# A change to a kernel

A Trainium2 kernel in raw Bass. Each change is traced through the code before it is run; then its result is given, and at the end why.

## The inputs

From the reference program:

~~~python
D_MODEL = 1024
BATCH = 1
SEQ = 1024
DEPTH = 1
DEC_BATCH = 8
DEC_SEQ = 4
PAST_LEN = 8192
PAGE_SIZE = 128
D_MIX = D_MODEL
D_POOL = D_MIX // 4
POOL_WINDOWS = (2, 4, 8, 16)
N_POOL_GROUPS = len(POOL_WINDOWS)
POOL_GW = D_POOL // N_POOL_GROUPS
POOL_BUF = max(POOL_WINDOWS) - 1
D_SSM = D_MIX - D_POOL
SSM_HEADDIM = 64
SSM_HEADS = D_SSM // SSM_HEADDIM
SSM_GROUPS = 2
SSM_HPG = SSM_HEADS // SSM_GROUPS
SSM_STATE = 128
CONV_W = 4
CONV_DIM = D_SSM + 2 * SSM_GROUPS * SSM_STATE
CHUNK = 128
D_IN = D_POOL + D_SSM + CONV_DIM + SSM_HEADS
N_MEM = 256
MEM_HEADS = 4
MEM_HD = D_MODEL // MEM_HEADS
D_FF = 2816
EPS = 1e-6
kernel_name = 'hybrid_pool_ssd_macaron_decode_step'
~~~

The reference program's inputs, by name, type and shape:

~~~text
x_prompt: float32 [1, 1024, 1024]
x_sample: float32 [8, 4, 1024]
mem_prompt: float32 [1, 256, 1024]
cache_mem_k: float32 [1, 8, 256, 4, 256]
cache_mem_v: float32 [1, 8, 256, 4, 256]
state_pool: float32 [1, 8, 15, 256]
state_conv: float32 [1, 8, 3, 1280]
state_ssm: float32 [1, 8, 12, 64, 128]
g_ffn1: float32 [1, 1024]
w1_gate: float32 [1, 1024, 2816]
w1_up: float32 [1, 1024, 2816]
w1_down: float32 [1, 2816, 1024]
g_mix: float32 [1, 1024]
w_in: float32 [1, 1024, 2316]
conv_w: float32 [1, 4, 1280]
conv_b: float32 [1, 1280]
dt_bias: float32 [1, 12]
a_log: float32 [1, 12]
d_skip: float32 [1, 12]
ssm_norm: float32 [1, 768]
w_pool: float32 [1, 4, 64, 64]
pool_scale: float32 [1, 256]
w_out: float32 [1, 1024, 1024]
g_mem: float32 [1, 1024]
w_mem_k: float32 [1, 1024, 1024]
w_mem_v: float32 [1, 1024, 1024]
g_xq: float32 [1, 1024]
w_xq: float32 [1, 1024, 1024]
w_xo: float32 [1, 1024, 1024]
g_ffn2: float32 [1, 1024]
w2_gate: float32 [1, 1024, 2816]
w2_up: float32 [1, 1024, 2816]
w2_down: float32 [1, 2816, 1024]
g_final: float32 [1024]
~~~

## The kernel

This version passes the check below. Parts that the changes do not touch are left out, as marked.

~~~python
from contextlib import ExitStack
import concourse.bass as bass
from concourse import mybir
F32 = mybir.dt.float32
F32R = mybir.dt.float32r
I32 = mybir.dt.int32
ALU = mybir.AluOpType
ACT = mybir.ActivationFunctionType
AX = mybir.AxisListType
P = 128
D = 1024
KT = D // P
SEQ = 1024
# ... lines 14 to 16 left out
T = SEQ + NS
# ... lines 18 to 24 left out
D_POOL, D_SSM, CONV_DIM, HEADS, HD, ST = 256, 768, 1280, 12, 64, 128
HG = HEADS // 2
CH = SEQ // P
Y_MID = (1, 3, 5)
YT = D_SSM // P
# ... lines 30 to 38 left out
U_F1, U_IN, U_MEM, U_KV, U_OUT, U_XQ, U_XO, U_F2 = 0, 66, 84, 86, 102, 110, 118, 126
# ... lines 40 to 44 left out
def wait(eng, sem, value):
    if not (isinstance(value, int) and value <= 0):
        eng.wait_ge(sem, value)
def cols(n):
    return slice(n * TN, (n + 1) * TN)
def bc(ap, shape):
    return ap.to_broadcast(shape)
def build(nc, A, O):
    ctx = ExitStack()
    with ctx:
# ... lines 55 to 130 left out
        xs = sb("xs", "MID", 4 * T * 4, [P, YT, T])
# ... lines 132 to 146 left out
        xdt_s = hh("xdt_s", [NS, HEADS, HD])
        xde_s = hh("xde_s", [NS, HEADS, HD])
# ... lines 149 to 151 left out
        ytok = hh("ytok", [NS, HEADS * HD])
        dsk = sb("dsk", "HH", 0, [P, YT, HD])
        xdt = [sb("xdt0", "HH", 7168, [P, HEADS, HD]), sb("xdt1", "HH", 4096, [P, HEADS, HD])]
        btok = [sb("btok0", "HH", 22528, [P, 2, P]), sb("btok1", "HH", 2048, [P, 2, P])]
        sm = [sb("sm0", "HH", 23552, [P, 2, P]), sb("sm1", "HH", 3072, [P, 2, P])]
        xde = [sb("xde0", "HL", 20736, [P, HEADS, HD]), sb("xde1", "RB", 0, [P, HEADS, HD])]
        dec = [sb("dec0", "HH", 10240, [P, HEADS, P]), sb("dec1", "HH", 24576, [P, HEADS, P]),
               sb("dec2", "HL", 8448, [P, HEADS, P])]
        eacsT = sb("eacsT", "HH", 28672, [CH * HEADS, P])
        cea = [sb("cea0", "HH", 16384, [P, HEADS, P]), sb("cea1", "HL", 14592, [P, HEADS, P])]
        hT = sb("hT", "HH", 30720, [P, HEADS * HD])
# ... lines 163 to 165 left out
        yb = sb("yb", "HH", 4096, [P, 3 * HD])
        hc = sb("hc", "HL", 0, [P, HEADS * HD])
# ... lines 168 to 179 left out
        acs = hl("acs", [P, CH, HEADS])
# ... lines 181 to 186 left out
        acsT = hl("acsT", [CH * HEADS, P])
        ser = [sb(f"ser{i}", "HH", 10240 + 448 * i, [P, NTT, HEADS]) for i in range(7)]
        dtab = sb("dtab", "HH", 10240 + 3584, [NS, HEADS, HD])
# ... lines 190 to 208 left out
        bank = [ctx.enter_context(nc.psum_tensor(f"bank{i}", [P, 512], F32)) for i in range(8)]
        x_spill = nc.dram_tensor("x_spill", [P, KT, T], F32).ap()
        kT_spill = nc.dram_tensor("kT_spill", [P, KT, NMEM], F32).ap()
        acs_row = nc.dram_tensor("acs_row", [CH * HEADS, P], F32).ap()
        eacs_row = nc.dram_tensor("eacs_row", [CH * HEADS, P], F32).ap()
# ... lines 214 to 229 left out
        dve_c = sem("dve_c")
# ... lines 231 to 249 left out
        wg_ready, xd_ready, yd_ready, yo_ready, st_ready, yc_done, hc_ready, h_upd, yt_ready, y_ev, g_done = (
            sem("wg_ready"), sem("xd_ready"), sem("yd_ready"), sem("yo_ready"), sem("st_ready"), sem("yc_done"),
            sem("hc_ready"), sem("h_upd"), sem("yt_ready"), sem("y_ev"), sem("g_done"))
        s_hout = sem("s_hout")
        acs_c, c_ready, xe_ready, h0_sc, c_sum = (sem("acs_c"), sem("c_ready"), sem("xe_ready"),
# ... lines 255 to 275 left out
        wv = {n: kview(n) for n in ("w1_gate", "w1_up", "w1_down", "w2_gate", "w2_up", "w2_down", "w_in", "w_out",
# ... lines 277 to 283 left out
        def chunk(q):
            ch, M = (8, NS) if q == 0 else (q - 1, P)
            return ch, M, slice(ch * P, ch * P + M)
# ... lines 287 to 306 left out
        def slot_of(w):
            return 2 + (w - U_KV) % 4 if U_KV <= w < U_OUT else w % 6
# ... lines 309 to 312 left out
        def x_bank(half):
            return bank[(4, 5, 7)[half % 3]]
        block = ctx.enter_context(nc.Block())
        def wait_slot(eng, w, i):
            if isinstance(i, int):
                w, i = w + 6 * i, 0
                if U_KV <= w < U_OUT:
# ... lines 320 to 325 left out
                if U_OUT <= w < U_OUT + 6:
                    k = w - U_OUT
# ... lines 328 to 335 left out
                if U_OUT <= w < U_F2:
                    group, second = divmod((w - U_OUT) // 2, 2)
# ... lines 338 to 349 left out
        def _(eng):
            def unit(u, src, i=None):
                w = u if i is None else u + 6 * i
                wait(eng, w_ready, w - 1)
                dst = raws[ring(u)][:, :].rearrange("p (a b) -> p a b", a=src.shape[1])
                eng.dma_start(dst, src).then_inc(w_dma[ring(u)], 16)
# ... lines 356 to 364 left out
            def ffn_unit(u0, name, i, j):
                kind = ("gate", "up", "gate", "up", "down", "down")[j]
                view = wv[f"{name}_{kind}"]
# ... lines 368 to 372 left out
                unit(u0 + j, src, i)
# ... lines 374 to 399 left out
            for k in range(4):
                unit(U_IN + k, wv["w_in"][:, :, IN_BLOCKS[k] * P:(IN_BLOCKS[k] + 1) * P])
# ... lines 402 to 404 left out
            eng.dma_start(wdt[:, :, :], wv["w_in"][:, :, 2304:2316]).then_inc(s_wdt, 16)
# ... lines 406 to 413 left out
            for k in range(4, 6):
                unit(U_IN + k, wv["w_in"][:, :, IN_BLOCKS[k] * P:(IN_BLOCKS[k] + 1) * P])
# ... lines 416 to 419 left out
            def tail_out(m):
                eng.wait_ge(tail_c, m + 1)
                s = m % 2
                if m < 10:
                    c = slice(m * P, (m + 1) * P)
# ... lines 425 to 427 left out
                else:
                    c = slice((m - 10) * P, (m - 9) * P)
# ... lines 430 to 433 left out
            unit(U_IN + 6, wv["w_in"][:, :, IN_BLOCKS[6] * P:(IN_BLOCKS[6] + 1) * P])
            for k in range(7, 18):
                unit(U_IN + k, wv["w_in"][:, :, IN_BLOCKS[k] * P:(IN_BLOCKS[k] + 1) * P])
# ... lines 437 to 440 left out
            for t in range(2):
                unit(U_MEM + t, mp[:, t:t + 1, :])
            tail_out(10)
            tail_out(11)
            def kv_unit(j):
                half, k = j // 4 % 2, j % 4 * 2
                unit(U_KV + j, wv[("w_mem_k", "w_mem_v")[j // 8]][:, k:k + 2, 512 * half:512 * half + 512])
# ... lines 448 to 455 left out
            def dec_load(q_):
                eng.dma_start(dec[(q_ - 1) % 3][:, :, :].rearrange("p h l -> p (h l)"),
                              acs_row.rearrange("r l -> (r l)")[HEADS * P * (q_ - 1):HEADS * P * q_].partition_broadcast(P))\
                   .then_inc(s_x[(q_ - 1) % 3], 16)
            def cea_load(q_):
                eng.dma_start(cea[q_ % 2][:, :, :].rearrange("p h l -> p (h l)"),
# ... lines 462 to 486 left out
            for k in range(2):
                unit(U_OUT + k, wv["w_out"][:, :, k * P:(k + 1) * P])
            eng.wait_ge(s_h0n, YT)
            eng.dma_start(h0_out[:, 0:4 * YT, :], h0[:, 0:4, :, :].rearrange("p b j n -> p (b j) n")).then_inc(s_h0[0], 16)
            eng.wait_ge(s_x[4], 48)
            eng.wait_ge(yo_ready, NB)
            eng.wait_ge(s_ktout, 64)
            dec_load(1)
            dec_load(2)
            kv_out(3)
            for j in range(YT):
                eng.wait_ge(s_h0n, YT + j + 1)
                eng.dma_start(h0_out.rearrange("p (b j) n -> p b j n", j=YT)[:, 4:8, j, :], h0[:, 4:8, j, :])\
                   .then_inc(s_h0o, 16)
                if j == 1:
# ... lines 502 to 521 stand in the diff
            eng.wait_ge(c_sum, CH + 1)
            eng.dma_start(x[:, 0:YT, cols(2)], x_spill[:, 0:YT, cols(2)]).then_inc(s_back[2], 16)
            for k in (6, 7):
                unit(U_OUT + k, wv["w_out"][:, :, k * P:(k + 1) * P])
            eng.wait_ge(po_lo, NT)
            eng.dma_start(x[:, YT:KT, :], x_spill[:, YT:KT, :]).then_inc(s_brow, 16)
            for k in range(4):
                unit(U_XQ + k, wv["w_xq"][:, :, k * P:(k + 1) * P])
            for n in range(NT):
                eng.wait_ge(f_x, 24 * CHUNKS + 12 + 4 * (n + 1))
                eng.dma_start(x_spill[:, :, cols(n)], x[:, :, cols(n)]).then_inc(s_spill, 16)
            for k in range(4, 8):
                unit(U_XQ + k, wv["w_xq"][:, :, k * P:(k + 1) * P])
# ... lines 535 to 544 left out
            for k in range(4):
                unit(U_XO + k, wv["w_xo"][:, :, k * P:(k + 1) * P])
# ... lines 547 to 558 left out
            for k in range(4, 6):
                unit(U_XO + k, wv["w_xo"][:, :, k * P:(k + 1) * P])
# ... lines 561 to 564 left out
            for k in (6, 7):
                unit(U_XO + k, wv["w_xo"][:, :, k * P:(k + 1) * P])
# ... lines 567 to 585 left out
        def _(eng):
# ... lines 587 to 625 left out
            xh = xb[:, 0:D_SSM].rearrange("p (h d) -> p h d", d=HD)
            eng.wait_ge(t1_ev, 2)
            eng.tensor_tensor(xdt_s[:, :, :], xh, bc(dt_[0:NS, 8, :].unsqueeze(2), [NS, HEADS, HD]), ALU.mult).then_inc(xd_ready, 1)
            eng.tensor_tensor(xde_s[:, :, :], xh, bc(dedt[0:NS, 8, :].unsqueeze(2), [NS, HEADS, HD]), ALU.mult).then_inc(xd_ready, 1)
            link(eng.memset(cm[:, :, :], 0.0))
            eng.tensor_copy(cm[:, :, :].rearrange("p g (b x) -> p g b x", b=NB)[:, :, :, 0:SL],
                            bcT[:, 2:4, SEQ:T].rearrange("p g (b t) -> p g b t", b=NB)).then_inc(s_mask, 1)
            for b in range(NB):
                eng.wait_ge(s_h0t, 2 * b + 2)
                eng.tensor_tensor(h0[:, b, :, :], h0[:, b, :, :], bc(ea_s[:, :, NS + b].unsqueeze(2), [P, YT, ST]), ALU.mult)\
                   .then_inc(h0_sc, 1)
            eng.wait_ge(y_ev, 1)
            smp = slice(SEQ, T)
            eng.tensor_tensor(xs[:, :, smp], xs[:, :, smp], z[:, :, smp], ALU.mult).then_inc(g_done, 1)
            def end_weight(q_):
                eng.wait_ge(xd_ready, 2 + q_)
                wait(eng, st_ready, q_ - 2)
                if q_ == 1:
# ... lines 644 to 649 stand in the diff
                a = z[:, :, chunk(q_)[2]]
                eng.wait_ge(r_sq, 11 + q_ + 1)
                link(eng.tensor_tensor(a[:, 0:3, :], a[:, 0:3, :], a[:, 3:6, :], ALU.add))
                link(eng.tensor_tensor(a[:, 0, :], a[:, 0, :], a[:, 1, :], ALU.add))
                eng.tensor_tensor(a[:, 0, :], a[:, 0, :], a[:, 2, :], ALU.add).then_inc(g_done, 1)
            end_weight(1)
            end_weight(2)
            for q_ in range(2, CH + 1):
                eng.wait_ge(h_upd, q_ - 1)
                eng.tensor_tensor(hc[:, :].rearrange("p (h d) -> p h d", d=HD),
                                  hT[:, :].rearrange("p (h d) -> p h d", d=HD),
                                  bc(cd[:, q_ - 1, :].unsqueeze(2), [P, HEADS, HD]), ALU.mult).then_inc(hc_ready, 1)
                if q_ < CH:
                    end_weight(q_ + 1)
            add_squares(CH - 1)
            add_squares(CH)
# ... lines 666 to 688 left out
        def _(eng):
            c = [0]
            def hi_unit(u0, j, i):
                w = u0 + j
                if isinstance(i, int) and w + 6 * i >= U_END:
                    return
                wait_slot(eng, w, i)
                eng.wait_ge(w_dma[ring(w)], 48 * i + ring_count(w))
                eng.activation(w_hi[:, slot_of(w), :], raws[ring(w)][:, :], ACT.Copy).then_inc(w_hid, 1)
            def hi_pair(w):
                hi_unit(w, 0, 0)
                hi_unit(w, 1, 0)
# ... lines 701 to 704 left out
            def norm_sq(v, n, src):
                wait(eng, n_st, stat_index(v, n))
# ... lines 707 to 710 left out
            def x_evac(t):
                M = P if t < 8 else NS
# ... lines 713 to 715 left out
            def r_square(t):
                M = P if t < 8 else NS
                wait(eng, r_sq, t)
# ... lines 719 to 721 left out
            def ffn_turn(f, i, t):
# ... lines 723 to 727 left out
                wait(eng, f_d, 264 * f + 24 * i - 24 + 8 * (n + 1))
                eng.activation(mid_hi[:, stage, cols(n)], prod[:, t % 2, :], ACT.Copy).then_inc(f_mh, 1)
            def ffn(u0, f, i):
                for t in range(6):
                    ffn_turn(f, i, t)
                    if t == 0:
                        hi_unit(u0, 4, i)
                        hi_unit(u0, 5, i)
                    if t >= 4:
                        hi_unit(u0, 2 * t - 2, i)
                        hi_unit(u0, 2 * t - 1, i)
            def ffn_last_split(u0, f, v, base_, g):
# ... lines 740 to 745 left out
                for t in range(4):
                    ffn_turn(f, i, t)
                    if t == 0:
                        hi_unit(u0, 4, i)
                        hi_unit(u0, 5, i)
                split(0)
                ffn_turn(f, i, 4)
                hi_unit(u0, 6, i)
                hi_unit(u0, 7, i)
                ffn_turn(f, i, 5)
                hi_unit(u0, 8, i)
                hi_unit(u0, 9, i)
                split(1)
                split(2)
            def ffn_last_rows(u0, f, base_):
                i = CHUNKS - 1
                for t in range(4):
                    ffn_turn(f, i, t)
                    if t == 0:
                        hi_unit(u0, 4, i)
                        hi_unit(u0, 5, i)
# ... lines 767 to 788 left out
            hi_unit(U_F1, 0, 0)
            for k in range(4):
                norm_hi(0, k, x, G1)
            hi_unit(U_F1, 1, 0)
# ... lines 793 to 797 left out
            hi_unit(U_F1, 2, 0)
            r_square(1)
            hi_unit(U_F1, 3, 0)
# ... lines 801 to 812 left out
            hi_unit(U_F1, 4, 0)
            hi_unit(U_F1, 5, 0)
# ... lines 815 to 829 left out
            for t in (4, 5):
                ffn_turn(0, 0, t)
                hi_unit(U_F1, 2 * t - 2, 0)
                hi_unit(U_F1, 2 * t - 1, 0)
# ... lines 834 to 846 left out
            def conv_tap(m):
                pc = pre[m % 2]
                ps = pc[:, 3 + SEQ:].rearrange("p (b t) -> p b t", t=7)
                d = xs[:, m, :] if m < 6 else bcT[:, m - 6, :]
# ... lines 851 to 857 left out
            for pair in range(9):
# ... lines 859 to 875 left out
                for n in range(NT):
# ... lines 877 to 888 left out
                    if n == 1 and 1 <= pair <= 5:
                        for m in (2 * pair - 2, 2 * pair - 1):
                            eng.wait_ge(conv_done, m + 1)
                            d = xs[:, m, :] if m < 6 else bcT[:, m - 6, :]
                            eng.activation(d, d, ACT.Silu).then_inc(xbc_ready, 1)
            def kv_evict(hv):
# ... lines 895 to 898 left out
                wait(eng, s_kvout, 16 * hv)
                for t in range(2):
                    eng.activation(kst[:, t, :], bank[6 + t][:, :], ACT.Copy, scale=nrm[:, 1, t:t + 1]).then_inc(kv_ev, 1)
            hi_unit(U_KV, 2, 0)
# ... lines 903 to 907 left out
            hi_unit(U_KV, 3, 0)
            hi_unit(U_KV, 4, 0)
# ... lines 910 to 925 left out
            hi_unit(U_KV, 5, 0)
# ... lines 927 to 931 left out
            for j in (6, 7, 8):
                hi_unit(U_KV, j, 0)
            for b in range(NB):
                eng.wait_ge(s_h0t, 2 * b + 1)
                wait(eng, yo_ready, b - 1)
# ... lines 937 to 939 left out
                if b < 7:
                    hi_unit(U_KV, 9 + b, 0)
# ... lines 942 to 944 left out
            eng.activation(yb[:, :], bank[2][:, 0:3 * HD], ACT.Copy).then_inc(yc_done, 1)
            kv_evict(3)
            hi_pair(U_OUT)
            def decays(q_):
                d_ = dec[(q_ - 1) % 3]
                eng.wait_ge(s_x[(q_ - 1) % 3], 32 + 16 * ((q_ - 1) // 3 + 1))
                for g in range(2):
                    for h in range(HG * g, HG * g + HG):
                        ins = eng.activation(d_[:, h, :], d_[:, h, :], ACT.Relu, bias=acs[:, q_ - 1, h:h + 1], scale=-1.0)
                    link(ins)
                    eng.activation(d_[:, HG * g:HG * g + HG, :], d_[:, HG * g:HG * g + HG, :], ACT.Exp, scale=-1.0).then_inc(e_done, 1)
            def take_b(q_):
                eng.wait_ge(xd_ready, 2 + q_)
                wait(eng, st_ready, q_ - 2)
# ... lines 959 to 961 left out
            def y_square(q_):
                M, tok = chunk(q_)[1:]
# ... lines 964 to 966 left out
                eng.activation(z[:, :, tok], xs[:, :, tok], ACT.Square).then_inc(r_sq, 1)
            eng.wait_ge(s_h0x, 2)
            eng.wait_ge(xd_ready, 2)
            for j in range(YT):
                for e in range(2):
                    half = slice(64 * e, 64 * e + 64)
                    ins = eng.activation(dsk[half, j, :], ident[half, half], ACT.Copy, scale=dskip[half, j:j + 1])
            link(ins)
            take_b(1)
            eng.wait_ge(acs_c, 2)
            decays(1)
            for q_ in range(1, CH + 1):
                if q_ < CH:
# ... lines 980 to 987 stand in the diff
            pool_hi(0)
            for k in range(YT):
                if k == YT - 1:
                    eng.wait_ge(s_ho, 1)
                norm_hi(0, k, xs, GSSM, off=2)
            y_square(CH)
            eng.activation(hout[:, 0:4, :].rearrange("p j n -> p (j n)"), bank[7][:, :], ACT.Copy)
            eng.activation(hout[:, 4:6, :].rearrange("p j n -> p (j n)"), bank[6][:, 0:256], ACT.Copy)\
               .then_inc(s_hoc, 1)
            for n in (1, 2):
                pool_hi(n)
                for k in range(YT):
                    norm_hi(n, k, xs, GSSM, off=2)
# ... lines 1001 to 1008 left out
            for pair in range(3):
                hi_pair(U_OUT + 4 + 2 * pair)
# ... lines 1011 to 1021 left out
            def att_exp(i):
                t, h = divmod(i, MH)
                eng.wait_ge(a_m, 2 * t + h // 2 + 1)
                wait(eng, a_t, i - 1)
# ... lines 1026 to 1030 left out
            for i in range(NHT):
                if i + 2 < NHT:
                    att_exp(i + 2)
                if i < 2 * NB:
                    for g in (i % 2 * 2, i % 2 * 2 + 1):
                        eng.wait_ge(b_t, 4 * (i // 2) + g + 1)
                        if g == 0:
                            wait(eng, b_s, i // 2)
# ... lines 1039 to 1061 left out
            def y_out(t):
                M = P if t < 8 else NS
# ... lines 1064 to 1069 left out
        def _(eng):
# ... lines 1071 to 1088 left out
            def w_split(u, i=0):
                w = u + 6 * i
                if isinstance(w, int) and w >= U_END:
                    return
                eng.wait_ge(w_hid, w + 1)
                eng.tensor_tensor(w_lo[:, slot_of(u), :], raws[ring(u)][:, :], w_hi[:, slot_of(u), :].bitcast(F32), ALU.subtract)\
                   .then_inc(w_ready, 1)
            def w_pair(w):
                w_split(w)
                w_split(w + 1)
            def norm_rs(v, n):
                w, sl = stat_index(v, n), slice(3 * n, 3 * n + 3)
# ... lines 1101 to 1118 left out
            def x_evac(t):
                M = P if t < 8 else NS
# ... lines 1121 to 1123 left out
            def x_stats(g):
                sl = slice(3 * g, 3 * g + 3)
                eng.wait_ge(r_sq, 3 * g + 3)
                wait(eng, x_bc, g)
# ... lines 1128 to 1141 left out
            def ffn_gate(f, i, t):
                gi, n = 66 * f + t + 6 * i, TURNS[t][1]
                eng.wait_ge(f_g, gi + 1)
                wait(eng, f_p, gi - 1)
                eng.tensor_tensor(gate[:, t % 2, :], bank[t % 2][:, 0:TN], rb[:, cols(n)], ALU.mult).then_inc(f_gs, 1)
            def ffn_up(f, i, t):
                gi, n = 66 * f + t + 6 * i, TURNS[t][1]
                eng.wait_ge(f_u, gi + 1)
                wait(eng, f_ml, gi - 1)
# ... lines 1151 to 1166 left out
            def ffn_head(u0, f, i):
                w_split(u0 + 2, i)
                w_split(u0 + 3, i)
# ... lines 1170 to 1174 left out
                w_split(u0 + 4, i)
                w_split(u0 + 5, i)
# ... lines 1177 to 1180 left out
            def ffn_tail(u0, f, i, low=None):
# ... lines 1182 to 1189 left out
                w_split(u0 + 6, i)
                ffn_gate(f, i, 5)
                ffn_mid(f, i, 4)
                w_split(u0 + 7, i)
# ... lines 1194 to 1209 left out
            w_split(U_F1)
# ... lines 1211 to 1213 left out
            w_split(U_F1 + 1)
# ... lines 1215 to 1218 left out
            w_split(U_F1 + 2)
            w_split(U_F1 + 3)
# ... lines 1221 to 1229 left out
            w_split(U_F1 + 4)
            w_split(U_F1 + 5)
# ... lines 1232 to 1258 left out
            w_split(U_F1 + 6, last)
            ffn_gate(0, last, 5)
            ffn_mid(0, last, 4)
            w_split(U_F1 + 7, last)
# ... lines 1263 to 1324 left out
            def evict_dt(c_):
                a, w_ = DT_TILES[c_]
                eng.wait_ge(dt_raw, c_ + 1)
                wait(eng, dt_ready, c_ - 1)
# ... lines 1329 to 1342 left out
            w_split(U_F1 + 8, last)
            w_split(U_F1 + 9, last)
# ... lines 1345 to 1352 left out
            w_pair(U_IN + 4)
# ... lines 1354 to 1361 left out
            def conv(m):
# ... lines 1363 to 1366 left out
                d = xs[:, m, :] if m < 6 else bcT[:, m - 6, :]
                ds_ = d[:, SEQ:T].rearrange("p (b t) -> p b t", t=SL)
                for k in range(1, 4):
# ... lines 1370 to 1372 left out
                    ins = eng.scalar_tensor_tensor(out=ds_, in0=ps[:, :, k:k + SL], scalar=wk, in1=ds_,
# ... lines 1374 to 1387 left out
            for pair in range(1, 6):
# ... lines 1389 to 1402 left out
                w_pair(U_IN + 4 + 2 * pair)
# ... lines 1404 to 1407 left out
            for i in range(2):
# ... lines 1409 to 1430 left out
                for half, wn in ((0, WINDOWS[2 * i]), (1, WINDOWS[2 * i + 1])):
                    r = slice(64 * half, 64 * half + 64)
                    s = (win_a, win_b)[half]
# ... lines 1434 to 1437 left out
                if i == 0:
                    evict_in(6, 1, 0)
                    w_pair(U_IN + 16)
# ... lines 1441 to 1443 left out
            def mem_low(t):
                eng.wait_ge(w_hid, U_MEM + t + 1)
                for k in range(KT):
                    tk = slice(t * P, (t + 1) * P)
# ... lines 1448 to 1456 left out
            for n in range(NT):
# ... lines 1458 to 1461 left out
                if n == 1:
                    w_pair(U_KV)
# ... lines 1464 to 1478 left out
            w_split(U_KV + 2)
# ... lines 1480 to 1486 left out
            w_split(U_KV + 3)
# ... lines 1488 to 1497 left out
            link(eng.tensor_copy(dtab[:, :, :], bc(dta[0:NS, 8, :].unsqueeze(2), [NS, HEADS, HD])))
            eng.sem_inc(s_decd, 1)
            w_split(U_KV + 4)
# ... lines 1501 to 1507 left out
            def take_x(q_):
                o = q_ % 2
                by_dt = lambda a, b: bc(dt_[:, q_ - 1, a:b].unsqueeze(2), [P, b - a, HD])
# ... lines 1511 to 1519 left out
                link(eng.tensor_tensor(xdt[o][:, 0:8, :], bank[0][:, :].rearrange("p (h d) -> p h d", d=HD), by_dt(0, 8), ALU.mult))
                eng.wait_ge(t1, 2 * q_ + 2)
                link(eng.tensor_tensor(xdt[o][:, 8:12, :], bank[1][:, 0:256].rearrange("p (h d) -> p h d", d=HD), by_dt(8, 12),
# ... lines 1523 to 1529 left out
            def weigh(q_):
                for g in range(2):
                    eng.wait_ge(e_done, 2 * q_ + g)
                    e3 = dec[(q_ - 1) % 3][:, g * HG:(g + 1) * HG, :]
                    eng.tensor_tensor(e3, e3, bc(sm[q_ % 2][:, g, :].unsqueeze(1), [P, HG, P]), ALU.mult).then_inc(wg_ready, 1)
            def scale_c(q_):
                eng.wait_ge(s_x[3], 32 + 16 * (q_ - 1))
                for g in range(2):
                    c3 = cea[q_ % 2][:, g * HG:(g + 1) * HG, :]
                    eng.tensor_tensor(c3, c3, bc(bcT[:, 2 + g, (q_ - 1) * P:q_ * P].unsqueeze(1), [P, HG, P]), ALU.mult)\
                       .then_inc(c_ready, 1)
            def gate_chunk(q_):
                tok = chunk(q_)[2]
                a, b = (bank[i] for i in y_pair(q_))
                eng.wait_ge(yd_ready, q_ + 1)
                link(eng.tensor_tensor(xs[:, 0:4, tok], a[:, :].rearrange("p (j l) -> p j l", j=4), z[:, 0:4, tok], ALU.mult))
                link(eng.tensor_tensor(xs[:, 4:6, tok], b[:, 0:256].rearrange("p (j l) -> p j l", j=2), z[:, 4:6, tok], ALU.mult))
                eng.sem_inc(y_ev, 1)
            def update_state(q_):
                tail_ = bank[y_pair(q_ + 1)[1]][:, 256:512]
                eng.wait_ge(st_ready, q_)
                if q_ > 1:
                    eng.wait_ge(hc_ready, q_ - 1)
                    link(eng.tensor_tensor(hT[:, 0:512], hc[:, 0:512], bank[7][:, :], ALU.add))
                    link(eng.tensor_tensor(hT[:, 512:768], hc[:, 512:768], tail_, ALU.add))
                else:
                    link(eng.tensor_copy(hT[:, 0:512], bank[7][:, :]))
                    link(eng.tensor_copy(hT[:, 512:768], tail_))
                eng.sem_inc(h_upd, 1)
# ... lines 1559 to 1571 left out
            w_split(U_KV + 5)
            w_split(U_KV + 6)
            tok = slice(SEQ, T)
# ... lines 1575 to 1579 left out
            for g in range(2):
                eng.wait_ge(e_done, 1)
                e3 = ew[:, g * HG * NS:(g + 1) * HG * NS].rearrange("p (h l) -> p h l", h=HG)
                eng.tensor_tensor(e3, e3, bc(sm_s[:, g * NS:(g + 1) * NS].unsqueeze(1), [NS, HG, NS]), ALU.mult)\
                   .then_inc(wg_ready, 1)
# ... lines 1585 to 1589 left out
            w_pair(U_KV + 7)
            eng.wait_ge(yt_ready, 1)
            for j in range(YT):
                ins = eng.scalar_tensor_tensor(out=xs[:, j, tok], in0=xs[:, j, tok], scalar=dskip[:, j:j + 1],
# ... lines 1594 to 1599 left out
            def add_state(i):
                half, j = i // YT, i % YT
                bs = slice(4 * half, 4 * half + 4)
                eng.wait_ge(s_h0st, i + 1)
                eng.wait_ge(h0_sc, 4 * half + 4)
                eng.tensor_tensor(h0[:, bs, j, :], h0[:, bs, j, :],
                                  bx_bank(i)[:, :].rearrange("p (b n) -> p b n", b=4), ALU.add).then_inc(s_h0n, 1)
            for b in range(NB):
                eng.wait_ge(s_h0t, 2 * b + 2)
                wait(eng, yo_ready, b - 1)
# ... lines 1610 to 1614 left out
                if b < 7:
                    w_split(U_KV + 9 + b)
# ... lines 1617 to 1619 left out
            t3 = hT[:, 0:YT * NS].rearrange("p (j t) -> p j t", j=YT)
            for c_, q_, p0, p1, x_ in ((192, 0, 0, P, 0), (320, 1, 0, P, 2), (0, 0, 0, HD, 1), (0, 1, HD, P, 1)):
                ins = eng.tensor_tensor(t3[p0:p1, x_:YT:3, :],
# ... lines 1623 to 1625 left out
            link(eng.tensor_tensor(xs[:, :, tok], xs[:, :, tok], t3, ALU.add))
            eng.sem_inc(y_ev, 1)
            take_x(1)
            for i in range(7, 2 * YT):
                add_state(i)
                if i == 8:
                    mask_scores(1)
                if i == 9:
                    w_pair(U_OUT)
            weigh(1)
            take_x(2)
            mask_scores(2)
            for q_ in range(1, CH + 1):
# ... lines 1639 to 1651 stand in the diff
                                  ALU.subtract).then_inc(po_lo, 1)
            def y_diag(g):
                eng.wait_ge(x_bc, 6 + g)
                for c_ in range(3):
                    eng.tensor_scalar(diag[:, c_ * P:(c_ + 1) * P], ident[:, :], nrm[:, 1, 3 * g + c_:3 * g + c_ + 1], None,
                                      ALU.mult).then_inc(x_dg, 1)
            def y_factors(g):
                a, b = 3 * P * g, min(3 * P * (g + 1), T)
                eng.wait_ge(x_bc, 6 + g + 1)
                link(eng.tensor_copy(rb[:, a:b], bank[6][:, 0:b - a]))
                eng.sem_inc(x_rb, 1)
            pool_low(0)
            for k in range(YT):
                norm_lo(2, 0, k, xs, GSSM, off=2)
            pool_low(1)
            for k in range(YT):
                norm_lo(2, 1, k, xs, GSSM, off=2)
            eng.wait_ge(c_sum, CH + 1)
# ... lines 1670 to 1707 left out
            for k in range(YT):
                norm_lo(2, 2, k, xs, GSSM, off=2)
            for m in range(2, 4):
                add_pair(4 + m, m, 1)
            w_pair(U_OUT + 4)
            for m in range(4):
                add_pair(8 + m, m, 2)
            w_pair(U_OUT + 6)
            for m in range(4):
                add_pair(12 + m, 4 + m, 0)
            w_pair(U_XQ)
# ... lines 1719 to 1734 left out
            w_pair(U_XQ + 2)
# ... lines 1736 to 1752 left out
            w_pair(U_XQ + 4)
# ... lines 1754 to 1760 left out
            for nq in range(8, 24):
                evict_q(nq)
                if nq in (11, 13, 22):
                    w_pair(U_XQ + 6 + 2 * (11, 13, 22).index(nq))
# ... lines 1765 to 1786 left out
            def att_lo(i):
                eng.wait_ge(a_oh, i + 1)
                t, h = divmod(i, MH)
                tk = slice(t * P, (t + 1) * P)
# ... lines 1791 to 1807 left out
            for i in range(NHT):
# ... lines 1809 to 1812 left out
                wait(eng, a_o, i - 1)
# ... lines 1814 to 1821 left out
            for d_ in range(2):
                ins = eng.tensor_tensor(by_half(h_lo)[:, :, d_, :], bank[7][:, P * d_:P * d_ + P].rearrange("p (h t) -> p h t", h=MH),
                                        by_half(h_hi)[:, :, d_, :].bitcast(F32), ALU.subtract)
            ins.then_inc(a_ol, 1)
            w_pair(U_XO + 4)
# ... lines 1827 to 1829 left out
            w_pair(U_XO + 6)
            for m in range(4):
                add_out(12 + m, 4 + m, 0)
            w_pair(U_F2)
# ... lines 1834 to 1851 left out
            w_pair(U_F2 + 2)
# ... lines 1853 to 1861 left out
            w_split(U_F2 + 4)
            w_split(U_F2 + 5)
# ... lines 1864 to 1877 left out
            def y_out(t):
                M = P if t < 8 else NS
# ... lines 1880 to 1887 left out
            def y_scale(group):
                t = slice(0, 5) if group == 0 else slice(5, 9)
# ... lines 1890 to 1928 left out
        def _(eng):
# ... lines 1930 to 1945 left out
            def x_turn(t):
                M = P if t < 8 else NS
                eng.wait_ge(s_x[t % 5], 16 * (t // 5 + 1))
                for half in (2 * t, 2 * t + 1):
                    if half >= 3:
                        eng.wait_ge((tr_act, tr_dve)[(half - 3) % 2], (half - 3) // 2 + 1)
                    h = half % 2
                    for k in range(4):
                        mm = eng.transpose(x_bank(half)[:, k * P:k * P + M],
                                           xin[t % 5][0:M, (4 * h + k) * P:(4 * h + k + 1) * P], ident[0:M, 0:M])
                    mm.then_inc(tr_ready, 1)
            def x_spread(g):
                eng.wait_ge(x_dg, 3 * g + 3)
                wait(eng, x_rb, g)
                for c_ in range(3):
                    M = P if 3 * g + c_ < 8 else NS
# ... lines 1962 to 1970 left out
            def ffn_half(u0, f, i, t, what, v=None):
# ... lines 1972 to 1974 left out
                wait(eng, (f_gs, f_us)[what], gi - 1)
                out = bank[2 * what + t % 2][:, 0:TN]
                for k in range(KT):
                    ks = slice(k * P, (k + 1) * P)
# ... lines 1979 to 1986 left out
            def ffn_down(u0, f, i, n, between=None):
                eng.wait_ge(f_ml, 66 * f + 2 * (n + 1) + 6 * i)
                for m in range(KT):
                    dl = 8 * n + m
                    wait(eng, f_x, FXB[f] + dl + 24 * i - 2)
                    out = down_bank(dl)[:, 0:TN]
                    ms = slice(m * P, (m + 1) * P)
# ... lines 1994 to 2013 left out
            def ffn_first(u0, f, v):
                eng.wait_ge(w_ready, u0 + 2)
                wait(eng, f_x, FXB[f])
# ... lines 2017 to 2080 left out
            def project(w, n, v=None):
                s = w % 6
                if U_OUT <= w < U_XQ:
                    j = pj[0] - 54
                    wait(eng, p_pfree, j - 1)
                    if j == 0:
                        eng.wait_ge(y_ev, CH + 1)
                    if w < U_OUT + 4:
                        eng.wait_ge(po_lo, n + 1)
                    for k in range(2):
                        ks = slice(k * P, (k + 1) * P)
# ... lines 2092 to 2094 left out
                wait(eng, p_free, pj[0] - 3)
                out = bank[pj[0] % 4][:, 0:TN]
                first = 2 if U_OUT <= w < U_XQ else 0
                for k in range(first, KT):
                    ks = slice(k * P, (k + 1) * P)
# ... lines 2100 to 2105 left out
            def tail_turn(m):
# ... lines 2107 to 2109 left out
                wait(eng, tail_c, m // 2 * 2)
# ... lines 2111 to 2124 left out
            def dt_turn(c_):
                eng.wait_ge(dt_copied, c_ + 1)
                a, w_ = DT_TILES[c_]
                for t in range(a // P, (a + w_ + P - 1) // P):
                    M = min(P, T - t * P)
# ... lines 2130 to 2132 left out
            def pool_means():
                eng.wait_ge(s_wpool, 64)
                mean = (ue[0], win_a)
                for i in range(2):
                    eng.wait_ge(pmix, i + 1)
                    for n in range(NT):
                        g = 3 * i + n
                        wait(eng, po_hi, g - 1)
# ... lines 2141 to 2161 left out
            def kv_half(j, kk):
                hv, s = j // 4, slot_of(U_KV + j)
                if kk == 0:
                    eng.wait_ge(w_ready, U_KV + j + 1)
                    if j % 4 == 0:
                        wait(eng, kv_ev, 2 * hv)
                k, wc = j % 4 * 2 + kk, slice(512 * kk, 512 * kk + 512)
                for t in range(2):
                    ms = slice(t * P, (t + 1) * P)
# ... lines 2171 to 2177 left out
            def key_turn(h):
                eng.wait_ge(kv_ev, 2 * h + 2)
                for p_ in range(2):
                    wait(eng, kt_copied, p_ + 1 if h else 0)
# ... lines 2182 to 2243 left out
            def turn_x(q_):
                ch, M, tok = chunk(q_)
# ... lines 2246 to 2251 left out
                for j in range(8):
                    src = xs[:, j, tok] if j < 6 else bcT[:, j - 6, tok]
# ... lines 2254 to 2256 left out
            def scores_bc(q_):
                ch, M, tok = chunk(q_)
# ... lines 2259 to 2264 left out
                for g in range(2):
                    mm = eng.matmul(bank[2 if q_ else 0][0:M, M * g:M * g + M], bcT[:, g, tok], bcT[:, 2 + g, tok], start=True,
# ... lines 2267 to 2278 left out
            tok = slice(SEQ, T)
            eng.wait_ge(e_done, 1)
            eng.wait_ge(xd_ready, 1)
            for h in range(HEADS):
                if h % HG == 0:
                    eng.wait_ge(wg_ready, h // HG + 1)
                mm = eng.matmul(y_bank(h // HG)[0:NS, HD * (h % HG):HD * (h % HG) + HD], ew[:, NS * h:NS * h + NS],
# ... lines 2286 to 2294 left out
            def turn_state(b):
# ... lines 2296 to 2298 left out
                wait(eng, s_h0a, b - 1)
                wait(eng, s_h0d, b - 1)
# ... lines 2301 to 2305 left out
            def new_state(i):
                half, j = i // YT, i % YT
# ... lines 2308 to 2310 left out
                wait(eng, s_h0n, i if i <= YT else i - 2)
                eng.matmul(bx_bank(i)[:, :], xde_s[:, 2 * j:2 * j + 2, :].rearrange("p a b -> p (a b)"),
                           bx[:, j // 3, 4 * half:4 * half + 4, :].rearrange("p a b -> p (a b)"), start=True,
                           stop=True).then_inc(s_h0st, 1)
            turn_state(0)
            for b in range(NB):
# ... lines 2317 to 2331 left out
                for g in range(2):
                    for half in range(2):
                        c_, p_ = 384 * g + 192 * half, NS * (2 * g + half)
# ... lines 2335 to 2343 left out
            for p_, a in ((0, P), (HD, 0)):
                mm = eng.matmul(bank[2][p_:p_ + HD, 0:P], yb[:, a:a + HD], ident[:, :], start=True, stop=True)
            mm.then_inc(yt_ready, 1)
            for i in range(7, 2 * YT):
                new_state(i)
                if i == 8:
                    scores_bc(1)
            def chunk_y(q_):
                a, b = (bank[i] for i in y_pair(q_))
                tok = chunk(q_)[2]
                wait(eng, y_ev, q_ - 1)
                if q_ < 3:
                    eng.wait_ge(s_h0n, 2 * YT)
                if q_ == 1:
# ... lines 2358 to 2379 stand in the diff
                eng.wait_ge(xe_ready, q_)
                eng.wait_ge(t1_ev, 2 + q_)
                wait(eng, h_upd, q_ - 1)
                wait(eng, y_ev, q_)
                x_ = xde[q_ % 2][:, :, :].rearrange("p h d -> p (h d)")
                eng.matmul(bank[7][:, 0:384], btok[q_ % 2][:, 0, :], x_[:, 0:384], start=True, stop=True)
                eng.matmul(bank[7][:, 384:512], btok[q_ % 2][:, 1, :], x_[:, 384:512], start=True, stop=True)
                eng.matmul(tail_, btok[q_ % 2][:, 1, :], x_[:, 512:768], start=True, stop=True).then_inc(st_ready, 1)
            def chunk_sums(q_):
                ch, M, tok = chunk(q_)
                added = q_ > CH - 2
                if added:
                    eng.wait_ge(g_done, 1 + q_ - (CH - 2))
# ... lines 2393 to 2395 left out
                for j in range(nj):
                    mm = eng.matmul(bank[2][0:M, 480 + ch:481 + ch], z[:, j, tok], ones[:, 0:1], start=j == 0, stop=j == nj - 1)
# ... lines 2398 to 2400 left out
            for q_ in range(1, CH + 1):
                chunk_y(q_)
                chunk_state(q_)
                if q_ + 2 <= CH:
                    turn_x(q_ + 2)
                eng.wait_ge(sm_done, min(q_ + 2, CH + 1))
                if q_ >= 2:
                    chunk_sums(q_ - 2)
                if q_ + 2 <= CH:
                    scores_bc(q_ + 2)
            eng.wait_ge(h_upd, CH)
            for j in range(YT):
                o = bank[7][:, P * j:P * j + P] if j < 4 else bank[6][:, P * (j - 4):P * (j - 4) + P]
                mm = eng.transpose(o, hT[:, P * j:P * j + P], ident[:, :])
            mm.then_inc(s_ho, 1)
            def y_spread(g):
# ... lines 2417 to 2420 left out
                for c_ in range(3):
                    M = P if 3 * g + c_ < 8 else NS
# ... lines 2423 to 2425 left out
            def project_all(u0, first=None, last=None):
                for group in range(2):
                    for n in range(NT):
                        for four in range(4):
# ... lines 2430 to 2433 left out
                            if group == 0 and n == 0 and first == 2:
                                if four == 0:
                                    chunk_sums(CH - 1)
                                    chunk_sums(CH)
# ... lines 2438 to 2447 left out
            project_all(U_OUT, first=2, last=3)
# ... lines 2449 to 2451 left out
            def scores(t, hb):
                wait(eng, a_e, MH * (t - 1) + 2 * hb + 2)
# ... lines 2454 to 2459 left out
            def values(i):
                t, h = divmod(i, MH)
                eng.wait_ge(a_c, i + 1)
                wait(eng, a_ol, i - 1)
# ... lines 2464 to 2469 left out
            def turn_p(i):
                eng.wait_ge(a_n, i + 1)
                wait(eng, a_c, i if i < 20 else i - 1)
# ... lines 2473 to 2478 left out
            def sample_turn(b, g):
                if g == 0:
                    eng.wait_ge(s_kr[b % 2], 16 * (b // 2 + 1))
                wait(eng, b_ta, 4 * b + g - 1)
# ... lines 2483 to 2539 left out
            def y_half(t, h):
                M = P if t < 8 else NS
# ... lines 2542 to 2559 left out
            def y_stat(group):
                for c_, t in enumerate((range(5), range(5, 9))[group]):
                    M = P if t < 8 else NS
# ... lines 2563 to 2593 left out
_INS = ['x_prompt', 'x_sample', 'mem_prompt', 'cache_mem_k', 'cache_mem_v', 'state_pool', 'state_conv', 'state_ssm',
        'g_ffn1', 'w1_gate', 'w1_up', 'w1_down', 'g_mix', 'w_in', 'conv_w', 'conv_b', 'dt_bias', 'a_log', 'd_skip',
        'ssm_norm', 'w_pool', 'pool_scale', 'w_out', 'g_mem', 'w_mem_k', 'w_mem_v', 'g_xq', 'w_xq', 'w_xo',
        'g_ffn2', 'w2_gate', 'w2_up', 'w2_down', 'g_final']
_OUTS = [('y_prompt', (1, SEQ, D)), ('y_sample', (NB, SL, D)), ('mem_k_prompt', (1, 1, NMEM, MH, MHD)),
         ('mem_v_prompt', (1, 1, NMEM, MH, MHD)), ('pool_prompt', (1, 1, PBUF, D_POOL)),
         ('conv_prompt', (1, 1, 3, CONV_DIM)), ('ssm_prompt', (1, 1, HEADS, HD, ST)),
         ('pool_sample', (1, NB, PBUF, D_POOL)), ('conv_sample', (1, NB, 3, CONV_DIM)),
         ('ssm_sample', (1, NB, HEADS, HD, ST))]
def kernel(**inputs):
# ... lines 2604 to 2608 left out
    arrays, ins, outs = {}, {}, {}
    for name in _INS:
        a = _np.ascontiguousarray(inputs[name])
        arrays[f"in_{name}_dram"] = a
        ins[name] = nc.dram_tensor(f"in_{name}_dram", a.shape, _mybir.dt.from_np(a.dtype), kind="ExternalInput").ap()
    for name, shape in _OUTS:
        outs[name] = nc.dram_tensor(f"out_{name}_dram", shape, _mybir.dt.float32, kind="ExternalOutput").ap()
    build(nc, ins, outs)
    r = _run(nc, [arrays], core_ids=[0])
    return tuple(r.results[0][f"out_{name}_dram"] for name, _ in _OUTS)
~~~

## The check

Each version is built for the chip and then run in the instruction-level simulator with its race detector on. The run must end, and the outputs must be finite and agree with the reference within bounds. A version can fail by a data race, a semaphore race, a deadlock, NaN or inf, wrong values, a read of memory that it has not written, or a refusal by the build. The simulator fills memory that was never written with NaN and refuses most reads of bytes that still belong to an earlier tile.

## Change 1, to the kernel above

~~~diff
--- before.py
+++ after.py
@@ -502,20 +502,20 @@
                     eng.wait_ge(s_h0[0], 48)
                     dec_load(3)
             cea_load(2)
-            for k in (2, 3):
-                unit(U_OUT + k, wv["w_out"][:, :, k * P:(k + 1) * P])
             for q_ in range(2, CH):
                 eng.wait_ge(yd_ready, q_)
                 eng.wait_ge(c_ready, 2 * (q_ - 1))
                 cea_load(q_ + 1)
                 if q_ + 2 <= CH:
                     dec_load(q_ + 2)
-                if q_ == 6:
-                    for k in (4, 5):
+                if q_ == 4:
+                    for k in (2, 3):
                         unit(U_OUT + k, wv["w_out"][:, :, k * P:(k + 1) * P])
             for n in range(2):
                 eng.wait_ge(c_sum, (4, 7)[n])
                 eng.dma_start(x[:, 0:YT, cols(n)], x_spill[:, 0:YT, cols(n)]).then_inc(s_back[n], 16)
+            for k in (4, 5):
+                unit(U_OUT + k, wv["w_out"][:, :, k * P:(k + 1) * P])
             eng.wait_ge(s_hoc, 1)
             eng.dma_start(O["ssm_prompt"].rearrange("l a (j e) d n -> (e d) (l a j) n", e=2), hout[:, :, :])\
                .then_inc(s_hout, 16)
@@ -644,6 +644,7 @@
                     eng.wait_ge(s_kvout, 64)
                 if q_ == 2:
                     eng.wait_ge(s_h0o, 16 * YT)
+                wait(eng, c_ready, 2 * (q_ - 1))
                 eng.tensor_tensor(xde[q_ % 2][:, :, :], xdt[q_ % 2][:, :, :],
                                   bc(dedt[:, q_ - 1, :].unsqueeze(2), [P, HEADS, HD]), ALU.mult).then_inc(xe_ready, 1)
             def add_squares(q_):
@@ -980,8 +981,8 @@
                     decays(q_ + 1)
                     take_b(q_ + 1)
                 y_square(q_ - 1)
-                if q_ in (2, 4):
-                    hi_unit(U_OUT, q_ // 2 + 1, 0)
+                if q_ in (5, 6):
+                    hi_unit(U_OUT, q_ - 3, 0)
             def pool_hi(n):
                 eng.activation(h_hi[:, 0:2, cols(n)], pool_out[:, :, cols(n)], ACT.Copy).then_inc(po_hi, 1)
             eng.wait_ge(st_ready, CH)
@@ -1639,13 +1640,13 @@
                 if q_ < CH:
                     weigh(q_ + 1)
                     scale_c(q_ + 1)
+                if q_ == CH:
+                    w_pair(U_OUT + 2)
                 gate_chunk(q_)
                 update_state(q_)
                 if q_ + 2 <= CH:
                     take_x(q_ + 2)
                     mask_scores(q_ + 2)
-                if q_ in (2, 4):
-                    w_split(U_OUT + q_ // 2 + 1)
             def pool_low(n):
                 eng.wait_ge(po_hi, 7 + n)
                 eng.tensor_tensor(h_lo[:, 0:2, cols(n)], pool_out[:, :, cols(n)], h_hi[:, 0:2, cols(n)].bitcast(F32),
@@ -2358,22 +2359,22 @@
                     eng.wait_ge(kv_ev, 8)
                     eng.wait_ge(e_done, 3)
                 eng.wait_ge(xd_ready, 2 + q_)
-                wait(eng, h_upd, q_ - 1)
-                for j in range(YT):
-                    o = a[:, P * j:P * j + P] if j < 4 else b[:, P * (j - 4):P * (j - 4) + P]
-                    heads = [(2 * j + e, o[64 * e:64 * e + 64, :]) for e in range(2)]
-                    for e in range(2):
-                        half = slice(64 * e, 64 * e + 64)
-                        eng.matmul(o[half, :], dsk[half, j, :], xs[half, j, tok], start=True, stop=False)
-                    if j % 3 == 0:
-                        eng.wait_ge(wg_ready, 2 * q_ + j // 3 + 1)
-                    for h, oh in heads:
-                        mm = eng.matmul(oh, xdt[q_ % 2][:, h, :], dec[(q_ - 1) % 3][:, h, :], start=False, stop=q_ == 1)
-                    if q_ > 1:
-                        if j % 3 == 0:
-                            eng.wait_ge(c_ready, 2 * (q_ - 2) + j // 3 + 1)
-                        for h, oh in heads:
-                            mm = eng.matmul(oh, hT[:, HD * h:HD * h + HD], cea[q_ % 2][:, h, :], start=False, stop=True)
+                outs, ends = [], (6, 7, 10, 11)
+                for h in range(HEADS):
+                    j, half = h // 2, slice(64 * (h % 2), 64 * (h % 2) + 64)
+                    outs.append(a[half, P * j:P * j + P] if j < 4 else b[half, P * (j - 4):P * (j - 4) + P])
+                    eng.matmul(outs[h], dsk[half, j, :], xs[half, j, tok], start=j in (0, 4), stop=False)
+                for h in range(HEADS):
+                    if h % HG == 0:
+                        eng.wait_ge(wg_ready, 2 * q_ + h // HG + 1)
+                    mm = eng.matmul(outs[h], xdt[q_ % 2][:, h, :], dec[(q_ - 1) % 3][:, h, :], start=False,
+                                    stop=q_ == 1 and h in ends)
+                if q_ > 1:
+                    eng.wait_ge(h_upd, q_ - 1)
+                    for h in range(HEADS):
+                        if h % HG == 0:
+                            eng.wait_ge(c_ready, 2 * (q_ - 2) + h // HG + 1)
+                        mm = eng.matmul(outs[h], hT[:, HD * h:HD * h + HD], cea[q_ % 2][:, h, :], start=False, stop=h in ends)
                 mm.then_inc(yd_ready, 1)
             def chunk_state(q_):
                 tail_ = bank[y_pair(q_ + 1)[1]][:, 256:512]
~~~

### Trace

1. The diff, in order.
 - SP queue: the `unit` loads of `U_OUT + 2, 3` move from before the `cea_load` loop to trip `q_ == 4`. Units 4 and 5 move behind the two `x_spill` reloads. This touches `raws`, `w_dma` and waits on `w_ready`.
 - `end_weight`: a new wait, `c_ready >= 2 * (q_ - 1)`, before `xde[q_ % 2]` is written.
 - Activation stream: `hi_unit(U_OUT, 2)` and `(U_OUT, 3)` go from q_ = 2, 4 to q_ = 5, 6.
 - Vector stream: the splits of units 2 and 3 go from the ends of trips 2 and 4 to trip 8, before `gate_chunk(8)`.
 - `chunk_y`: twelve skip matmuls first, then twelve `xdt` matmuls, then twelve `hT` matmuls. `start` is set only for j in (0, 4), `stop` only at heads 6, 7, 10, 11. The wait on `h_upd` moves behind the first two groups. This touches both banks of `y_pair(q_)`.

2. Weight units. `U_OUT` is 102. `unit(104)` waits `w_ready >= 103` and `unit(105)` waits 104; `w_pair(U_OUT)` at i == 9 supplies both before the chunk loop. On SP trip 4 the earlier waits are `yd_ready >= 4` (`chunk_y(3)`) and `c_ready >= 6` (`scale_c(4)`, vector trip 3). The Activation stream asks for unit 104 at its trip 5, after `decays(6)` and `take_b(6)`. Nothing before SP trip 4 needs that trip, so the load arrives.

3. Can the late splits block SP? `unit(106)` waits `w_ready >= 105` and `unit(107)` waits 106, met by `w_pair(104)` in vector trip 8. To reach that point the vector stream needs `scale_c(8)` from trip 7, hence `cea_load(8)` on SP trip 7, which is issued before units 106 and 107. The pair also needs `w_hid` 105 and 106, from Activation trips 5 and 6. `s_hoc` comes later on SP. There is no cycle. The slot waits inside `wait_slot` are partly left out; the printed counts stay in order.

4. Did the moved units carry an order for the `x` reloads? Units 106 and 107 used to wait on splits at the ends of vector trips 2 and 4. SP trip 7 still waits `c_ready >= 12`, which is `scale_c(7)` in vector trip 6, later than both. That order survives.

5. The new wait in `end_weight`. q_ = 1 waits for 0 and is skipped. q_ = 2 waits for 2, from `scale_c(2)` in vector trip 1, which needs `cea_load(2)` and no `xe_ready`. q_ = 5 waits for 8, from vector trip 4, ahead of `gate_chunk(4)`; its load `cea_load(5)` needs `yd_ready >= 4`. q_ = 8 waits for 14, from vector trip 7, ahead of `update_state(7)`. `scale_c(q_)` never waits on `st_ready(q_)`, so the new edge closes no loop. Only the vector stream raises `c_ready`, in order.

6. Accumulation flags. Is j = 1 safe with `start=False`? Heads 0 and 1 start in bank `a` on partitions 0-63 and 64-127. The Trainium skill's PSUM page says a start clears the written bits of the whole 2 KiB bank over the quadrants written. So j = 1, 2, 3 find clear bits and overwrite, and the next two matmuls add. Heads 8 and 9 do the same for bank `b`, j = 4 and 5. No second start falls between. The values come out right. The same clearing covers columns 256:512 of bank `b`, but clears bits, not data.

7. Those columns hold something. In `chunk_state(q_)`, `tail_ = bank[y_pair(q_ + 1)[1]][:, 256:512]` is written. The reader is `update_state(q_)`, with the same `tail_`, in `link(eng.tensor_tensor(hT[:, 512:768], hc[:, 512:768], tail_, ALU.add))`, or a `tensor_copy` for q_ = 1. `chunk_y(q_ + 1)` takes `b` from `y_pair(q_ + 1)` too: the same bank, at columns 0:256, all four quadrants. Before the change, `wait(eng, h_upd, q_ - 1)` stood ahead of every matmul of the chunk, so the reader had ended. Which wait does that job now?

8. By hand, the second chunk. PE: `chunk_state(1)` raises `st_ready` to 1. Then come `turn_x(3)`, the wait `sm_done >= 3`, and `scores_bc(3)`. `sm_done` 3 is reached by `mask_scores(2)`, issued by the vector stream before its chunk loop. `chunk_y(2)` then waits:
 - `y_ev >= 1`, from the sample rows;
 - `s_h0n >= 12`, from `add_state`, before the loop;
 - `xd_ready >= 4`, from `take_x(2)`, before the loop.
 The twelve skip matmuls follow; heads 8 to 11 write bank `b`. The vector stream may only now be in `update_state(1)`, reading `tail_` of that bank. The first wait on `h_upd >= 1` comes after 24 matmuls.

9. Do `wg_ready` waits help? They stand after the skip matmuls, and `wg_ready >= 5` comes from `weigh(2)` at the head of vector trip 1, before `update_state(1)`. No help. A middle trip, `chunk_y(5)`: `y_ev >= 4` is `gate_chunk(3)`; `xd_ready >= 7` is `take_x(5)`, the end of vector trip 3; the preceding `sm_done >= 6` is `mask_scores(5)`, also trip 3. The reader `update_state(4)` is in trip 4. The last, `chunk_y(8)`, is open against `update_state(7)` likewise. The waits in `turn_x`, `scores_bc` and `chunk_sums` are partly left out. Their printed purposes, transposes and scores into their own banks and squares gated by `r_sq`, give no reason for an `h_upd` wait.

10. Does sharing only the bank matter, with columns disjoint? The Trainium skill's PSUM page says a TensorE write and a VectorE read of one bank and quadrant at the same time collide even at disjoint columns, and must be guarded by bank. The PE loop shows that care: it waits on `sm_done` before `chunk_sums` writes column 480 + ch of bank 2, away from the score columns.

11. Other reads in `chunk_y`: `hT` is read only after `h_upd >= q_ - 1`, `cea` after `c_ready`, `dec` after `wg_ready`, `xdt` after `xd_ready`. These close.

12. Weighing. The queue moves and the new `c_ready` wait complete, and the flags give correct sums. What remains is PE writing bank `y_pair(q_)[1]` in `chunk_y(q_)`, q_ = 2 to 8, against the vector read of `tail_` in `update_state(q_ - 1)`, with no printed wait between. The forecast is a PSUM bank conflict, first at `chunk_y(2)`; the left-out waits are the main doubt.

Verdict before the run: it fails with a data race (chance of passing: 12 in 100).

### Result

The version failed with a data race.

~~~text
PsumBankConflict: PSUM bank conflict (core 0): DVE READ(bank4) and the earlier PE WRITE(bank4) both use PSUM bank 4, partitions 0-31, and nothing orders them: the earlier instruction is PE instruction #6678 and engine DVE is only synchronized with PE instructions through #6657.
Prior Instruction I-9725 :  PE Matmult out=[dt.float32@bank4_set+128:[[512, 64], [1, 128]]] in=[dt.float32@xs_107_set+5408:[[6336, 64], [1, 128]], dt.float32@dsk_120_set+320:[[384, 64], [1, 64]]] start_tensor_calc=False stop_tensor_calc=False tile_size=(64, 64) tile_position=(0, 0) 
Current Instruction I-3948 : DVE TensorCopy wait:S[dve_c]>=184 out=[dt.float32@hT_135_set+512:[[768, 128], [1, 256]]] in=[dt.float32@bank4_set+256:[[512, 128], [1, 256]]]  update:S[dve_c]++1
~~~

## Trying a fix

Step 7 found the lost order, and step 8 this instance. `dsk` +320 is 5*64 and `xs` +5408 is 5*1056+128: PE #6678 is head 10's skip matmul in `chunk_y(2)`, j = 5. The DVE copy from `bank4` +256 is `tail_` in `update_state(1)`. `h_upd` must precede head 8.

~~~diff
--- before.py
+++ after.py
@@ -2361,15 +2361,17 @@
                 eng.wait_ge(xd_ready, 2 + q_)
                 outs, ends = [], (6, 7, 10, 11)
-                for h in range(HEADS):
-                    j, half = h // 2, slice(64 * (h % 2), 64 * (h % 2) + 64)
-                    outs.append(a[half, P * j:P * j + P] if j < 4 else b[half, P * (j - 4):P * (j - 4) + P])
-                    eng.matmul(outs[h], dsk[half, j, :], xs[half, j, tok], start=j in (0, 4), stop=False)
-                for h in range(HEADS):
-                    if h % HG == 0:
-                        eng.wait_ge(wg_ready, 2 * q_ + h // HG + 1)
-                    mm = eng.matmul(outs[h], xdt[q_ % 2][:, h, :], dec[(q_ - 1) % 3][:, h, :], start=False,
-                                    stop=q_ == 1 and h in ends)
+                for part in (range(8), range(8, HEADS)):
+                    if part[0] == 8:
+                        wait(eng, h_upd, q_ - 1)
+                    for h in part:
+                        j, half = h // 2, slice(64 * (h % 2), 64 * (h % 2) + 64)
+                        outs.append(a[half, P * j:P * j + P] if j < 4 else b[half, P * (j - 4):P * (j - 4) + P])
+                        eng.matmul(outs[h], dsk[half, j, :], xs[half, j, tok], start=j in (0, 4), stop=False)
+                    for h in part:
+                        if h % HG == 0:
+                            eng.wait_ge(wg_ready, 2 * q_ + h // HG + 1)
+                        mm = eng.matmul(outs[h], xdt[q_ % 2][:, h, :], dec[(q_ - 1) % 3][:, h, :], start=False,
+                                        stop=q_ == 1 and h in ends)
                 if q_ > 1:
-                    eng.wait_ge(h_upd, q_ - 1)
                     for h in range(HEADS):
                         if h % HG == 0:
~~~

Heads 0 to 7 use bank `a`; heads 8 to 11 now touch bank `b` only after `update_state(q_ - 1)` has read `tail_`. Head 6 has already taken the second `wg_ready` wait, and `update_state(q_ - 1)` needs nothing from `chunk_y(q_)`, so no cycle appears. Each bank keeps its start-first order. The doubt is whether the left-out `y_pair` keeps bank `a` apart from `gate_chunk(q_ - 1)`, likely from the `y_ev` counts, and the moved weight units. Chance of passing: 77 in 100.

The patched version passed the check.

The passing run bears out the placement of the wait; the patched version was not run on a chip. The patch cures the fault: head 8 is the first write to `b`, and `h_upd` now stands before it. It gives up part of the change's overlap, since the skip and `xdt` matmuls of heads 8 to 11 no longer run beside the state update. That the left-out `y_pair` keeps bank `a` apart was a guess, marked likely.

## Why change 1 failed

The rule is on the Trainium skill's PSUM page: TensorE writing and VectorE reading one bank and quadrant at the same time raise `PSUM_COLLISION`, even at disjoint columns, and the read mostly returns wrong data. Before the change, the wait on `h_upd` ahead of every matmul of the chunk kept the two apart. A chip run in which the two accesses overlap would be harmed (not run).

The trace in hindsight. The forecast was right, by the real cause. Steps 7 and 8 decided it, and both hold. The first run settles the main doubt of steps 9 and 12 for the second chunk: no left-out wait orders that pair. The patched version keeps `start=j in (0, 4)`, the moved units and the new `c_ready` wait, so its pass bears out steps 2 to 6 in the simulator. Steps 3 and 9 leaned partly on lines left out, and said so. The later pairs, such as `chunk_y(8)` against `update_state(7)`, are named by no message; the moved wait covers them too.

To carry over. When a wait is moved behind some matmuls, list every access by another engine that it kept apart from them, read or write, including one to other columns in the same PSUM bank and quadrants, not just the operand the wait is named after.
